# A change to a kernel

A Trainium2 kernel in raw Bass. Each change is traced through the code before it is run; then its result is given, and at the end why.

## The inputs

From the reference program:

~~~python
D_MODEL = 1024
BATCH = 1
SEQ = 256
DEPTH = 2
N_MIXERS = 4
ALPHA = (2.0 * DEPTH) ** 0.25
BETA = (8.0 * DEPTH) ** -0.25
LN_EPS = 1e-5
NEG_INF = -1e30
TINY = 1e-30
ROPE_THETA = 10000.0
MLSTM_HEADS = 8
MLSTM_QK_DIM = D_MODEL // MLSTM_HEADS // 2
MLSTM_V_DIM = D_MODEL // MLSTM_HEADS
MLSTM_CONV = 4
MLSTM_CHUNK = 64
NSA_HEADS = 16
NSA_KV_HEADS = 4
NSA_HEAD_DIM = D_MODEL // NSA_HEADS
CMP_STRIDE = 16
CMP_BLK = 2 * CMP_STRIDE
SEL_BLK = 64
N_SEL = 16
NSA_WINDOW = 512
NSA_QB = 32
FORCE_SCORE = 1e4
DIL_HEADS = 16
DIL_HEAD_DIM = D_MODEL // DIL_HEADS
DIL_GROUPS = ((128, 1), (512, 4), (2048, 16))
POOL_WINDOWS = (2, 4, 8, 16)
POOL_GROUP = D_MODEL // len(POOL_WINDOWS)
N_EXPERTS = 64
TOP_K = 8
N_EXPERT_GROUPS = 8
TOPK_GROUPS = 4
EXPERT_FF = 256
SHARED_FF = 256
ROUTED_SCALE = 2.5
ROW_BLK = 128
PLE_DIM = 256
kernel_name = "hybrid_mlstm_nsa_dilated_pool_moe"
~~~

The reference program's inputs, by name, type and shape:

~~~text
x: float32 [1, 256, 1024]
p: float32 [2, 1, 256, 256]
ln_g: float32 [2, 2, 1024]
ln_b: float32 [2, 2, 1024]
mlstm_w_in: float32 [1, 1024, 3088]
mlstm_conv: float32 [1, 4, 1024]
mlstm_ig_bias: float32 [1, 8]
mlstm_fg_bias: float32 [1, 8]
mlstm_norm_g: float32 [1, 1024]
mlstm_w_out: float32 [1, 1024, 1024]
nsa_w_in: float32 [1, 1024, 2608]
nsa_cmp_pos_k: float32 [1, 32, 64]
nsa_cmp_pos_v: float32 [1, 32, 64]
nsa_cmp_wk: float32 [1, 32, 64, 64]
nsa_cmp_wv: float32 [1, 32, 64, 64]
nsa_w_out: float32 [1, 1024, 1024]
dil_w_in: float32 [0, 1024, 7168]
dil_w_out: float32 [0, 1024, 1024]
pool_w: float32 [0, 4, 256, 256]
pool_scale: float32 [0, 1024]
router_w: float32 [2, 1024, 64]
router_bias: float32 [2, 64]
exp_w_gate: float32 [2, 64, 1024, 256]
exp_w_up: float32 [2, 64, 1024, 256]
exp_w_down: float32 [2, 64, 256, 1024]
sh_w_gate: float32 [2, 1024, 256]
sh_w_up: float32 [2, 1024, 256]
sh_w_down: float32 [2, 256, 1024]
ple_w: float32 [2, 256, 1024]
ple_gate_w: float32 [2, 1024, 1024]
~~~

## The kernel

This version passes the check below. Parts that the changes do not touch are left out, as marked.

~~~python
from contextlib import ExitStack
import numpy as np
import concourse.bass as bass
from concourse import mybir
F32 = mybir.dt.float32
BF16 = mybir.dt.bfloat16
I32 = mybir.dt.int32
ALU = mybir.AluOpType
ACT = mybir.ActivationFunctionType
AX = mybir.AxisListType
P = 128
D = 1024
T = 256
NT = T // P
KD = D // P
# ... lines 16 to 19 left out
MH, MDK, MDV, MCONV = 8, 64, 128, 4
NH, NG, NDH = 16, 4, 64
NJ = NH // NG
CSTR, CBLK = 16, 32
NCMP = T // CSTR - 1
# ... lines 25 to 27 left out
SLOT = 2048
RING = 12
EPB = 4
CAP = 64
NBLK = T // CAP
# ... lines 33 to 37 left out
    before = [("xT", g) for g in range(4)] + ["logits", "pT", "sh_gate", "sh_up", "xgL", "xgH", "rank"]
    after = [("pw", q) for q in range(4)]
    return [(layer, g) for g in before], [(layer, g) for g in after]
def mlstm_groups():
    heads = [("S", 0)]
    for h in range(MH):
        heads += ([("S", h + 1)] if h + 1 < MH else []) + [("num", h)]
    return ([("x0T", g) for g in range(4)] + ["gates", "convT"] + [("qk", g) for g in range(4)] + ["gateT"]
            + [("B", g) for g in range(4)] + [("v", g) for g in range(4)] + [("o", g) for g in range(4)]
            + heads + [("mT", g) for g in range(4)])
def nsa_groups():
    units = []
    for w in range(NPAIR + 1):
# ... lines 51 to 58 stand in the diff
LOOP_GROUPS = len(BODY_GROUPS)
N_BODIES = NE // EPB
AT, LOOP_AT = {}, []
_n = 0
for _layer, _mixer in enumerate((mlstm_groups(), nsa_groups())):
    _before, _after = tail_groups(_layer)
    for _g in [(_layer, g) for g in _mixer] + _before:
# ... lines 66 to 74 left out
PIECE_LOOP, PIECE_MIX, PIECE_OUT, PIECE_SH, PIECE_PLE = [], [], [], [], []
_n = 0
for _layer in range(DEPTH):
    PIECE_MIX.append(_n)
    _n += PIECES_MIX[_layer]
    PIECE_OUT.append(_n)
    _n += 4
    PIECE_SH.append(_n)
    _n += 3
    PIECE_LOOP.append(_n)
    _n += LOOP_PIECES * N_BODIES
# ... lines 86 to 92 stand in the diff
USED = {}
_rows = 0
ROWS_BEFORE_LOOP = []
for _layer in range(DEPTH):
    _names = ([("qk", g) for g in range(4)] + [("v", g) for g in range(4)] + [("o", g) for g in range(4)] if _layer == 0
              else ["q0", "q1", "q2", "q3", "kc", "vc", "ks", "vs", "kw", "vw"])
    for _j, _g in enumerate(_names):
        USED[PIECE_MIX[_layer] + _j] = ("bank", AT[(_layer, _g)])
    for _j in range(4):
        _rows += 1
        USED[PIECE_OUT[_layer] + _j] = ("rows", _rows)
# ... lines 104 to 106 left out
    USED[PIECE_SH[_layer] + 2] = ("rows", _rows)
    ROWS_BEFORE_LOOP.append(_rows)
    for _i in range(N_BODIES):
        for _j, (_kind, _e) in enumerate(BODY):
# ... lines 111 to 113 left out
    for _j in range(1, 4):
        _rows += 1
        USED[PIECE_PLE[_layer] + _j] = ("rows", _rows)
    USED[PIECE_PLE[_layer] + 4] = ("pg", 4 * (_layer + 1))
CONST_COLS = {}
def constants():
    parts = []
    def add(name, a):
        a = np.asarray(a, np.float32).reshape(P, -1)
        at = sum(x.shape[1] for x in parts)
# ... lines 124 to 141 left out
    half = NDH // 2
# ... lines 143 to 168 left out
        self.eng, self.sem, self.n = eng, semaphore, {}
    def step(self, ins, semaphore=None):
        s = semaphore or self.sem
        self.n[str(s)] = n = self.n.get(str(s), 0) + 1
        ins.then_inc(s, 1)
        self.eng.wait_ge(s, n)
def build(nc, a, out):
    ctx = ExitStack()
    with ctx:
        def sb(name, shape, dt=F32):
            return ctx.enter_context(nc.sbuf_tensor(name, shape, dt))
        sems = {}
        def sem(name):
            if name not in sems:
                sems[name] = ctx.enter_context(nc.semaphore(name))
            return sems[name]
        ring = sb("ring", [P, RING, SLOT])
# ... lines 186 to 190 left out
        bufC = sb("bufC", [P, 2048])
# ... lines 192 to 200 left out
        pT = sb("pT", [P, 2, T])
# ... lines 202 to 224 left out
        conv_in = sb("conv_in", [32, P])
        conv_w = sb("conv_w", [P, 32])
        gbias = sb("gbias", [MH, 2])
        gtok = sb("gtok", [P, 4, MH])
        den2 = sb("den2", [P, 2])
        hmv = sb("hmv", [P, NT, MH, 2])
        hst = sb("hst", [P, 6])
# ... lines 232 to 238 stand in the diff
        nden = sb("nden", [P, NT, NH])
        nmax = sb("nmax", [P, 2, 2, NT])
        ident_bf = sb("ident_bf", [P, P], BF16)
        later_bf = sb("later_bf", [P, P], BF16)
        acc = ctx.enter_context(nc.psum_tensor("acc", [P, NT, D], F32))
        work = [ctx.enter_context(nc.psum_tensor(f"work{b}", [P, 512], F32)) for b in range(NB_WORK)]
        def cst(name):
# ... lines 246 to 248 left out
        landed = [sem(f"landed{s}") for s in range(RING)]
# ... lines 250 to 255 left out
        more = [{n: sem(f"more_{n}{layer}") for n in ("hot", "xg", "xg_read", "gu", "silu", "hid", "turn", "turn_read", "y", "y_read", "own")} for layer in range(DEPTH)]
# ... lines 257 to 267 left out
        def loop_read(eng, layer, g, i, last_body=False):
            b, use = loop_bank(layer, g)
            eng.wait_ge(bank_free[b], i * loop_uses + (use + 1 - (loop_uses if last_body else 0)))
        def full(ins, g):
            return ins.then_inc(bank_full[AT[g] % NB_WORK], 1)
        def wait_full(eng, g):
            eng.wait_ge(bank_full[AT[g] % NB_WORK], AT[g] // NB_WORK + 1)
            return work[AT[g] % NB_WORK]
        def free(ins, g):
            return ins.then_inc(bank_free[AT[g] % NB_WORK], 1)
        def wait_free(pe, g):
            if AT[g] >= NB_WORK:
                pe.wait_ge(bank_free[AT[g] % NB_WORK], AT[g] // NB_WORK)
            return work[AT[g] % NB_WORK]
        def wait_read(eng, g):
            eng.wait_ge(bank_free[AT[g] % NB_WORK], AT[g] // NB_WORK + 1)
        qk = bufA[:].rearrange("p (c t) -> p c t", c=8)
        v_aug = bufB[:].rearrange("p (t h e) -> p t h e", t=NT, h=MH)
        sig_o = bufC[:].rearrange("p (t c) -> p t c", t=NT)
# ... lines 287 to 289 left out
        mixT = bufA[:].rearrange("p (k t) -> p k t", k=KD)
        z_flat = z[:].rearrange("p t c -> p (t c)")
        silu_flat = silu[:].rearrange("p b c -> p (b c)")
        hid_flat = hid[:].rearrange("p b c -> p (b c)")
        def decay(h):
            if h < 5:
                return z_flat[:, 384 * h:384 * (h + 1)]
            if h < 7:
                return silu_flat[:, 384 * (h - 5):384 * (h - 4)]
            return hid_flat[:, 0:384]
        pt_m = [hid_flat[:, 384:768], cw_b[:].rearrange("p e t -> p (e t)")[:, 0:384]]
        cmp_w = [z_flat.rearrange("p (l e) -> p l e", e=NDH), bufD[:].rearrange("p (l e) -> p l e", e=NDH)]
# ... lines 302 to 310 stand in the diff
        vrep = cw_b[:].rearrange("p e t -> p (e t)")[:, 256:512]
        v_blk = z_flat[:, 1024:2048].rearrange("p (g j e) -> p g j e", g=NG, j=NJ)
        pcT = bufD[:, 1024:2048].rearrange("p (t g c) -> p t g c", t=NT, g=NG)
        u_p = [v[:, 0:768].rearrange("p (i c) -> p i c", i=2) for v in (silu_flat, z_flat)]
        u_pT = [bufD[:, lo:lo + 768].rearrange("p (i c) -> p i c", i=2) for lo in (0, 1024)]
        def pair_heads(w):
            half, j = w % 8 // 4, w % 4
            return [(2 * half + i) * NJ + j for i in range(2)]
        def head_rows(h):
            g = h // NJ
            return slice((g % 2) * NDH, (g % 2 + 1) * NDH), g // 2, (g // 2) * NJ + h % NJ
        x_part = [bufA[:].bitcast(BF16).rearrange("p (s t d) -> p s t d", s=2, t=NT)[:, s] for s in range(2)]
        x_part.append(bufC[:].bitcast(BF16).rearrange("p (s t d) -> p s t d", s=2, t=NT)[:, 0])
# ... lines 324 to 327 left out
        turned_e = [hid[:, pair, :] for pair in range(2)]
        block = ctx.enter_context(nc.Block())
        @block.sync
        def _(sp):
            def col(w, lo):
                return w.rearrange("(p k) n -> p k n", k=KD)[:, :, lo:lo + 256]
            def row(w, j, k=KD):
                return w.rearrange("(p k) n -> p k n", k=k)[:, 2 * j:2 * j + 2, :]
            def wait_slot(n, i=0):
                if n >= RING:
                    how, at = USED[n - RING]
                    if how == "rows":
                        sp.wait_ge(rows_used, at)
                    elif how == "pg":
                        sp.wait_ge(sem("pg_full"), at)
                    else:
                        sp.wait_ge(bank_full[at % NB_WORK], i * (LOOP_GROUPS // NB_WORK) + (at // NB_WORK + 1))
            def load(n, src):
                wait_slot(n)
                dst = ring[:, n % RING, :].rearrange("p (k n) -> p k n", k=src.shape[1])
                sp.dma_start(dst, src).then_inc(landed[n % RING], 16)
            sp.dma_start(x[:, 0], a["x"][0, 0:P]).then_inc(sem("ld_x0"), 16)
            sp.dma_start(const[:, 0:P], a["consts"][:, 0:P]).then_inc(sem("ld_ident"), 16)
            sp.dma_start(x[:, 1], a["x"][0, P:T]).then_inc(sem("ld_x1"), 16)
            for layer in range(DEPTH):
                w_in = a["mlstm_w_in" if layer == 0 else "nsa_w_in"][0]
                w_out = a["mlstm_w_out" if layer == 0 else "nsa_w_out"][0]
                n0 = PIECE_MIX[layer]
                for j in range(PIECES_MIX[layer]):
                    if layer == 1 and j < 4:
                        wait_slot(n0 + j)
                        dst = ring[:, (n0 + j) % RING, :].rearrange("p (k c g n) -> p k c g n", k=KD, c=2, g=2)
                        for c in range(2):
                            for par in range(2):
                                lo = ((2 * (j // 2) + par) * NJ + (j % 2) * 2 + c) * NDH
                                src = w_in.rearrange("(p k) n -> p k n", k=KD)[:, :, lo:lo + NDH]
                                sp.dma_start(dst[:, :, c, par, :], src).then_inc(landed[(n0 + j) % RING], 16)
# ... lines 365 to 371 stand in the diff
                n0 = PIECE_LOOP[layer]
                exp_w = {k: a[n][layer] for k, n in (("g", "exp_w_gate"), ("u", "exp_w_up"), ("d", "exp_w_down"))}
                for j, (kind, e) in enumerate(BODY):
                    wait_slot(n0 + j)
                    src = exp_w[kind][e].rearrange("(p k) n -> p (k n)", p=P)
                    sp.dma_start(ring[:, (n0 + j) % RING, :], src).then_inc(landed[(n0 + j) % RING], 16)
                with sp.Fori(0, N_BODIES - 1) as i:
                    for j, (kind, e) in enumerate(BODY):
                        wait_slot(n0 + LOOP_PIECES + j, i)
                        src = exp_w[kind][bass.ds(i * EPB + (EPB + e), 1)].rearrange("a (p k) n -> p (a k n)", p=P)
                        sp.dma_start(ring[:, (n0 + j) % RING, :], src).then_inc(landed[(n0 + j) % RING], 16)
                n0 = PIECE_PLE[layer]
                load(n0, row(a["ple_w"][layer], 0, 2))
                for j in range(4):
                    load(n0 + 1 + j, row(a["ple_gate_w"][layer], j))
# ... lines 387 to 389 left out
                sp.wait_ge(more_done[layer], 1)
                with sp.Fori(0, MORE // MORE_RUN) as run:
                    first_id = sp.value_load(more_i[0:1, bass.ds(run * MORE_RUN, 1)], min_val=0, max_val=NE * NBLK - 1)
                    with sp.If(first_id > 0):
                        with sp.Fori(0, MORE_RUN) as at:
                            m = run * MORE_RUN + at
                            block_id = sp.value_load(more_i[0:1, bass.ds(m, 1)], min_val=0, max_val=NE * NBLK - 1)
                            with sp.If(block_id > 0):
                                sp.wait_ge(more_done[layer], m + 1)
                                for j, kind in enumerate("gud"):
                                    src = exp_w[kind][bass.ds(block_id // NBLK, 1)].rearrange("a (p k) n -> p (a k n)", p=P)
                                    sp.dma_start(ring[:, (n0 + j) % RING, :], src).then_inc(more_landed[layer][j], 16)
                sp.wait_ge(sem("experts_done"), layer + 1)
            for t in range(NT):
                sp.wait_ge(sem("ple_done"), NT * (DEPTH - 1) + t + 1)
                sp.dma_start(out[0, t * P:(t + 1) * P], x[:, t]).then_inc(sem("stored"), 16)
            sp.wait_ge(sem("stored"), 16 * NT)
        @block.gpsimd
        def _(pool):
# ... lines 409 to 416 left out
            for layer in range(DEPTH):
# ... lines 418 to 421 left out
                if layer == 1:
                    wait_read(pool, (0, "gates"))
                    pool.dma_start(wgates[:], in_w[1][:, :, 2560:2608]).then_inc(sem("ld_gw"), 16)
                    for i, n in enumerate(("nsa_cmp_pos_k", "nsa_cmp_pos_v")):
                        for par in range(2):
                            pool.dma_start(pos_in[:, i, par * NDH:(par + 1) * NDH], a[n][0]).then_inc(sem("ld_pos"), 16)
                    pool.wait_ge(sem("ple_done"), NT)
                    for i, n in enumerate(("nsa_cmp_wk", "nsa_cmp_wv")):
                        for par in range(2):
                            dst = cmp_w[i][par * NDH:(par + 1) * NDH]
                            pool.dma_start(dst, a[n][0].rearrange("l d e -> d l e")).then_inc(sem("ld_cmpw"), 16)
# ... lines 433 to 449 left out
        def _(pe):
            mm = nc.tensor.matmul
# ... lines 452 to 458 left out
            def transposes(layer, name, src, ready):
                for t in range(NT):
                    pe.wait_ge(*ready[t])
                    groups = [(layer, (name, 2 * t + half)) for half in range(2)]
                    for g, last in zip(groups, turn_tile([wait_free(pe, g) for g in groups], src, t)):
                        full(last, g)
            def piece(n):
                pe.wait_ge(landed[n % RING], landed_value(n))
                return ring[:, n % RING, :]
            def proj_T(layer, name, n, interleaved=False):
                w = piece(n).rearrange("p (k c) -> p k c", k=KD)
                ps = wait_free(pe, (layer, name))
                for c in range(2):
                    cols = slice(c, None, 2) if interleaved else slice(c * P, (c + 1) * P)
# ... lines 473 to 490 left out
            def mlstm():
# ... lines 492 to 525 left out
                def scores(h):
                    rows, tile = slice((h % 2) * MDK, (h % 2 + 1) * MDK), h // 2
# ... lines 528 to 532 left out
                for h in range(MH):
# ... lines 534 to 540 left out
                    pt = pt_m[h % 2]
# ... lines 542 to 549 left out
            def nsa():
# ... lines 551 to 588 left out
                banks = [wait_free(pe, (1, f"cmp{par}")) for par in range(2)]
                for i in range(2):
                    for l in range(CBLK):
                        half, at = l // CSTR, l % CSTR
                        lo = at + half * CSTR
                        for par in range(2):
                            rows = slice(par * NDH, (par + 1) * NDH)
                            src = kp[rows, i, half, :, lo:lo + (NCMP - 1) * CSTR + 1:CSTR]
                            dst = banks[par][rows, i * 32:i * 32 + 2 * NCMP].rearrange("p (g c) -> p g c", g=2)
                            last = mm(dst, cmp_w[i][rows, l, :], src, start=(l == 0), stop=(l == CBLK - 1))
                            if i == 1 and l == CBLK - 1:
                                full(last, (1, f"cmp{par}"))
                for par in range(2):
                    wait_read(pe, (1, f"cmp{par}"))
                ps = wait_free(pe, (1, "kcrot"))
                full(mm(ps[:, 0:32], cst("rot"), kc_raw[:].rearrange("p g c -> p (g c)"), start=True, stop=True), (1, "kcrot"))
                ps = wait_free(pe, (1, "vcT"))
                for g in range(2):
                    last = nc.tensor.transpose(ps[:, g * P:(g + 1) * P], vrep_in[:, g].rearrange("p r c -> p (r c)"), ident)
# ... lines 608 to 621 stand in the diff
                    ps = wait_free(pe, (1, ("pcT", t)))
                    for g in range(NG):
                        last = nc.tensor.transpose(ps[:, g * P:(g + 1) * P], pcs[:, t, g, :], ident)
                    full(last, (1, ("pcT", t)))
# ... lines 626 to 636 stand in the diff
                    for q0, n in ((0, P), (P, T)):
                        for ps, (rows, pair, tile) in zip(banks, heads):
                            mm(ps[:, q0:q0 + n], qk[rows, tile, q0:q0 + P], kT_sw[rows, w // 8, pair, 0:n], start=True, stop=False)
                        for i, ps in enumerate(banks):
                            last = mm(ps[:, q0 + n - P:q0 + n], ident_bf[:], later_bf[:], start=False, stop=True)
                            if q0:
# ... lines 643 to 665 stand in the diff
                    if w:
                        pair_turn(w - 1)
# ... lines 668 to 676 stand in the diff
                transposes(layer, "xT", x[:], [(sem("ln_done"), NT * 2 * layer + t + 1) for t in range(NT)])
                for g in range(4):
                    wait_read(pe, (layer, ("xT", g)))
                pe.wait_ge(sem("ld_router"), 32 * (layer + 1))
                ps = wait_free(pe, (layer, "logits"))
                for t in range(NT):
                    for k in range(KD):
                        last = mm(ps[:, t * NE:(t + 1) * NE], xT[:, k, t * P:(t + 1) * P], router[:, k, :], start=(k == 0), stop=(k == KD - 1))
                full(last, (layer, "logits"))
# ... lines 686 to 691 left out
                full(last, (layer, "pT"))
# ... lines 693 to 701 left out
                mm(ps[:, 0:NE], cst("earlier"), cand[:, 0, :], start=True, stop=True)
                mm(ps[:, NE:2 * NE], cst("ones"), cand[:, 0, :], start=True, stop=False)
                mm(ps[:, NE:2 * NE], cst("earlier"), cand[:, 1, :], start=False, stop=True)
                mm(ps[:, 2 * NE:3 * NE], cst("ones"), cand[:, 0, :], start=True, stop=False)
                last = mm(ps[:, 2 * NE:3 * NE], cst("ones"), cand[:, 1, :], start=False, stop=True)
                full(last, (layer, "rank"))
                def gather(banks, n_slots):
                    per = KD // len(banks)
                    last = []
                    for k in range(KD):
                        dst = banks[k // per][:, (k % per) * n_slots:(k % per + 1) * n_slots]
# ... lines 713 to 733 left out
                def turn_weighted(ps, n_slots):
                    for t in range(NT):
                        src = weighted_1h[:, t].rearrange("p b c -> p (b c)")[:, 0:n_slots]
# ... lines 737 to 748 left out
                def scatter_half(turned, n_slots, half):
                    for t in range(NT):
                        src = turned[0:n_slots, 2 * P + t * P:2 * P + (t + 1) * P]
# ... lines 752 to 756 left out
                banks = [wait_free(pe, (layer, n)) for n in ("xgL", "xgH")]
# ... lines 758 to 760 left out
                with pe.Fori(0, N_BODIES) as i:
                    def loop_piece(kind, e):
                        n = n0 + BODY.index((kind, e))
                        pe.wait_ge(landed[n % RING], i * 16 + landed_value(n))
# ... lines 765 to 767 left out
                    def loop_gather(pair, n):
                        pe.wait_ge(sem("hot_ready"), i * 2 + (layer * (NE // 2 + 1) + n))
                        banks = [loop_wait_free(pe, layer, (g, pair), i) for g in ("xgL", "xgH")]
                        for g, last in zip(("xgL", "xgH"), gather(banks, 2 * CAP)):
                            loop_fills(last, (g, pair))
                    def loop_gate_up(pair):
                        w = [[loop_piece(k, 2 * pair + b) for k in "gu"] for b in range(2)]
                        ps = loop_wait_free(pe, layer, ("gu", pair), i)
# ... lines 776 to 778 left out
                    def loop_turn(pair):
                        pe.wait_ge(sem("weighted_ready"), i * 2 + (layer * (NE // 2 + 1) + pair + 1))
                        loop_read(pe, layer, ("gu", pair), i)
                        ps = loop_wait_free(pe, layer, ("turn", pair), i)
                        turn_hidden(ps)
                        loop_fills(turn_weighted(ps, 2 * CAP), ("turn", pair))
                    def loop_down(pair):
                        loop_read(pe, layer, ("turn", pair), i)
                        w = [loop_piece("d", 2 * pair + b) for b in range(2)]
                        banks = [loop_wait_free(pe, layer, ("y", pair, half), i) for half in range(2)]
# ... lines 789 to 843 left out
                for who in ("act", "dve"):
                    pe.wait_ge(sem("xT2_read_" + who), 2 * (layer + 1))
# ... lines 846 to 861 left out
        def _(act):
            af = nc.scalar.activation
            chain = Chain(act, sem("act_step"))
            def copies_T(layer, name, dst):
                for half in range(2):
                    ps = wait_full(act, (layer, (name, half)))
                    free(nc.scalar.copy(dst[:, 4 * half:4 * half + 4, 0:P], ps[:, :].rearrange("p (k c) -> p k c", k=4)), (layer, (name, half)))
            def mlstm():
# ... lines 870 to 875 left out
                for g in range(4):
                    wait_read(act, (0, ("qk", g)))
# ... lines 878 to 882 left out
                for g in range(4):
                    ps = wait_full(act, (0, ("v", g)))
                    src = ps[:, :].rearrange("p (t h e) -> p t h e", t=NT, h=2)
# ... lines 886 to 888 left out
                for g in range(4):
                    ps = wait_full(act, (0, ("o", g)))
                    src = ps[:, :].rearrange("p (t c) -> p t c", t=NT)
# ... lines 892 to 899 left out
            def nsa():
                copies_T(1, "x1T", xT)
                ps = wait_full(act, (1, "g"))
                free(af(gsig[:].rearrange("p t h c -> p t (h c)"), ps[:, 0:96].rearrange("p (t c) -> p t c", t=NT), ACT.Sigmoid), (1, "g"))
                for n, name in enumerate(("q0", "q1", "q2", "q3", "ks", "kw")):
# ... lines 905 to 907 left out
                    free(nc.scalar.copy(silu[:, n % 2, :], ps[:, :]), (1, name))
                    if name in ("ks", "kw"):
                        v = "vs" if name == "ks" else "vw"
                        ps = wait_full(act, (1, v))
                        free(nc.scalar.copy(v_sw[:, name == "kw"].rearrange("p t c -> p (t c)"), ps[:, :]), (1, v))
                act.wait_ge(sem("cs_ready"), 1)
                af(cs_s[:, :, :, 0:NCMP], cs_s[:, :, :, 0:NCMP], ACT.Exp, scale=NDH ** -0.5).then_inc(sem("cs_exp"), 1)
                for t in range(NT):
                    ps = wait_full(act, (1, ("pcT", t)))
                    free(nc.scalar.copy(pcT[:, t].rearrange("p g c -> p (g c)"), ps[:, :]), (1, ("pcT", t)))
                def turned(w):
                    ps = wait_full(act, (1, ("UT", w, 0)))
                    if w >= 2:
                        act.wait_ge(sem("u_pv"), 2 * (w - 2) + 1)
                    free(nc.scalar.copy(u_pT[w % 2][:, 0], ps[:, 0:384]), (1, ("UT", w, 0)))
                for w in range(NPAIR):
                    for i, h in enumerate(pair_heads(w)):
                        act.wait_ge(sem("u_max"), 2 * w + i + 1)
                        if w >= 2:
                            wait_full(act, (1, ("UT", w - 2, i)))
                        ps, p = wait_full(act, (1, ("US", w, i))), u_p[w % 2][:, i]
                        af(p[:, 0:P], ps[:, 0:P], ACT.Exp, scale=NDH ** -0.5, bias=nmax[:, w % 2, i, 0:1], accum_out=nden[:, 0, h:h + 1])
                        free(af(p[:, P:P + T], ps[:, P:P + T], ACT.Exp, scale=NDH ** -0.5, bias=nmax[:, w % 2, i, 1:2],
                                accum_out=nden[:, 1, h:h + 1]), (1, ("US", w, i)))
# ... lines 932 to 938 stand in the diff
                nc.scalar.copy(x_part[0], x[:]).then_inc(sem("x_part"), 1)
                ps = wait_full(act, (layer, "logits"))
                free(af(score[:].rearrange("p t e -> p (t e)"), ps[:, 0:NT * NE], ACT.Sigmoid), (layer, "logits"))
                for s in range(1, 3):
                    act.wait_ge(sem("x_rest"), 2 * layer + s)
                    nc.scalar.copy(x_part[s], x_rest).then_inc(sem("x_part"), 1)
                ps = wait_full(act, (layer, "sh_gate"))
                free(af(silu[:, 1, :], ps[:, :], ACT.Silu), (layer, "sh_gate"))
                ps = wait_full(act, (layer, "xgL"))
                free(nc.scalar.copy(xg[:, 0:4, :].rearrange("p k c -> p (k c)"), ps[:, :]), (layer, "xgL"))
                with act.Fori(0, N_BODIES) as i:
                    def read(ins, g):
                        ins.then_inc(bank_free[loop_bank(layer, g)[0]], 1)
                    def copied(g, dst):
                        ps = loop_full(act, layer, g, i)
                        read(nc.scalar.copy(dst, ps[:, :]), g)
                    def gate(pair):
                        ps = loop_full(act, layer, ("gu", pair), i)
# ... lines 957 to 968 left out
                with act.Fori(0, MORE // MORE_RUN) as run:
                    first_id = act.value_load(more_i[0:1, bass.ds(run * MORE_RUN, 1)], min_val=0, max_val=NE * NBLK - 1)
                    with act.If(first_id > 0):
                        with act.Fori(0, MORE_RUN) as at:
                            m = run * MORE_RUN + at
                            block_id = act.value_load(more_i[0:1, bass.ds(m, 1)], min_val=0, max_val=NE * NBLK - 1)
                            with act.If(block_id > 0):
                                act.wait_ge(s["xg"], m + 1)
                                nc.scalar.copy(xg[:, :, 0:CAP], work[0][:, :].rearrange("p (k c) -> p k c", k=KD)).then_inc(s["xg_read"], 1)
# ... lines 978 to 980 left out
                for half in range(2):
                    act.wait_ge(sem("xT2_full"), 4 * layer + half + 1)
                    src = acc[:, 0, half * 512:(half + 1) * 512].rearrange("p (k c) -> p k c", k=4)
                    nc.scalar.copy(xT[:, 4 * half:4 * half + 4, 0:P], src).then_inc(sem("xT2_read_act"), 1)
                for q in range(4):
                    act.wait_ge(sem("pg_full"), 4 * layer + q + 1)
                    c = slice((q % 2) * 512, (q % 2 + 1) * 512)
                    af(sig_o[:, q // 2, c], acc[:, q // 2, c], ACT.Sigmoid).then_inc(sem("sig_ready"), 1)
# ... lines 989 to 995 left out
        def _(dve):
            chain = Chain(dve, sem("dve_step"))
            step = chain.step
            copy, ts, tt, stt = nc.vector.tensor_copy, nc.vector.tensor_scalar, nc.vector.tensor_tensor, nc.vector.scalar_tensor_tensor
            def copies_T(layer, name, dst):
                for half in range(2):
                    g = (layer, (name, 2 + half))
                    ps = wait_full(dve, g)
                    free(copy(dst[:, 4 * half:4 * half + 4, P:T], ps[:, :].rearrange("p (k c) -> p k c", k=4)), g)
            def mlstm():
# ... lines 1006 to 1014 left out
                stt(gbuf[:, 2, :], gbuf[:, 1, :], -1.0, gbuf[:, 1, :], ALU.mult, ALU.max).then_inc(sem("gabs"), 1)
# ... lines 1016 to 1021 left out
                ts(gbuf[:, 5, :], gbuf[:, 5, :], -1.0, None, ALU.mult).then_inc(sem("gneg"), 1)
# ... lines 1023 to 1025 left out
                for g in range(4):
                    ps = wait_full(dve, (0, ("qk", g)))
                    for c in range(2):
                        ch = 2 * g + c
                        y, src = qk[:, ch, :], ps[:, c * T:(c + 1) * T]
# ... lines 1031 to 1069 left out
                ts(hmv[:, :, :, 1], hmv[:, :, :, 1], EPS, None, ALU.add).then_inc(sem("hvar"), 1)
# ... lines 1071 to 1082 left out
                for t in range(NT):
                    tt(hm_flat[:, t, :], hm_flat[:, t, :], sig_o[:, t, :], ALU.mult).then_inc(sem("mix_ready"), 1)
                copies_T(0, "mT", mixT)
            iota_pair = cst("iota").unsqueeze(1).unsqueeze(1).to_broadcast([P, NT, 2, CAP])
            def norm(n):
# ... lines 1088 to 1092 left out
                for t in range(NT):
                    step(stt(z[:, t, :], x[:, t, :], ALPHA, acc[:, t, :], ALU.mult, ALU.add), sem("acc_read") if t == NT - 1 else None)
# ... lines 1095 to 1098 left out
                    ts(lnmv[:, t, 1:2], lnmv[:, t, 1:2], EPS, None, ALU.add).then_inc(sem("ln_var"), 1)
                dve.wait_ge(sem("ld_ln"), 32 * n)
                for t in range(NT):
# ... lines 1102 to 1104 left out
                    step(stt(x[:, t, :], z[:, t, :], lnmv[:, t, 1:2], ln_p[:, 1, :], ALU.mult, ALU.add), sem("ln_done"))
# ... lines 1106 to 1165 left out
            def make_weighted(first):
                weight = cw[:, :, bass.ds(first, 2)].unsqueeze(3).to_broadcast([P, NT, 2, CAP])
                tt(weighted_1h[:], onehot[:], weight, ALU.mult).then_inc(sem("weighted_ready"), 1)
            def nsa():
# ... lines 1170 to 1177 left out
                def rope(n, name, dst):
                    ps = wait_full(dve, (1, name))
                    raw = silu[:, n % 2, :].rearrange("p (c t) -> p c t", c=2)
                    tmp = hid[:, n % 2, :].rearrange("p (c t) -> p c t", c=2)
# ... lines 1182 to 1186 left out
                def with_positions(i, name):
                    ps = wait_full(dve, (1, name))
                    for half in range(2):
                        for g in range(2):
                            src = ps[:, g * T:(g + 1) * T].rearrange("p (c l) -> p c l", l=CSTR)
                            pos = posT[:, i, half * CSTR:(half + 1) * CSTR].unsqueeze(1).to_broadcast([P, T // CSTR, CSTR])
                            last = tt(kp[:, i, half, g, :].rearrange("p (c l) -> p c l", l=CSTR), src, pos, ALU.add)
                    free(last, (1, name))
                rope(0, "rq0", qk[:, 0:2, :])
                rope(1, "rq1", qk[:, 2:4, :])
                rope(2, "rq2", qk[:, 4:6, :])
                with_positions(0, "kc")
                rope(3, "rq3", qk[:, 6:8, :])
# ... lines 1200 to 1202 left out
                step(nc.vector.memset(kc_raw[:], 0.0))
                step(nc.vector.memset(vrep_in[:], 0.0))
                step(nc.vector.memset(silu[:], 0.0))
                for par in range(2):
                    rows = slice(par * NDH, (par + 1) * NDH)
                    ps = wait_full(dve, (1, f"cmp{par}"))
                    copy(kc_raw[rows, :, 0:NCMP], ps[rows, 0:2 * NCMP].rearrange("p (g c) -> p g c", g=2))
                    for g in range(2):
                        v = ps[rows, 32 + g * NCMP:32 + (g + 1) * NCMP].unsqueeze(1).to_broadcast([NDH, 4, NCMP])
                        last = copy(vrep_in[rows, g, :, 0:NCMP], v)
                    free(last, (1, f"cmp{par}"))
                    wait_read(dve, (1, f"cmp{par}"))
                ps = wait_full(dve, (1, "kcrot"))
                cc = cst("cos_c").unsqueeze(1).to_broadcast([P, 2, 16])
# ... lines 1217 to 1224 stand in the diff
                    for j in range(NJ):
                        rows = slice(32 * j, 32 * (j + 1))
                        last = copy(v_blk[rows, g, j, :], ps[rows, g * NDH:(g + 1) * NDH])
                free(last, (1, "vcT"))
# ... lines 1229 to 1243 stand in the diff
                step(last, sem("cs_ready"))
                dve.wait_ge(sem("cs_exp"), 1)
                for t in range(NT):
                    mk = mmul[:, t, 0:NCMP].unsqueeze(1).to_broadcast([P, NH, NCMP])
                    last = tt(cs_s[:, t, :, 0:NCMP], cs_s[:, t, :, 0:NCMP], mk, ALU.mult)
                step(last)
# ... lines 1250 to 1284 stand in the diff
                        dve.wait_ge(sem("u_pv"), 2 * (w - 2) + 2)
                    free(copy(u_pT[w % 2][:, 1], ps[:, 0:384]), (1, ("UT", w, 1)))
                for w in range(NPAIR):
                    for i in range(2):
                        ps = wait_full(dve, (1, ("US", w, i)))
                        m = nmax[:, w % 2, i]
                        if w >= 2:
                            wait_read(dve, (1, ("US", w - 2, i)))
                        nc.vector.reduce_max(m[:, 0:1], ps[:, 0:P], axis=AX.X, negate=True)
                        step(nc.vector.reduce_max(m[:, 1:2], ps[:, P:P + T], axis=AX.X, negate=True))
# ... lines 1295 to 1305 stand in the diff
                free(copy(pT[:].rearrange("p k t -> p (k t)"), ps[:, :]), (layer, "pT"))
                choose(layer)
                ps = wait_full(dve, (layer, "sh_up"))
                wait_read(dve, (layer, "sh_gate"))
                free(tt(hid[:, 1, :], silu[:, 1, :], ps[:, :], ALU.mult), (layer, "sh_up"))
                assign_slots(layer)
                hot0 = layer * (NE // 2 + 1)
# ... lines 1313 to 1315 left out
                free(copy(xg[:, 4:8, :].rearrange("p k c -> p (k c)"), ps[:, :]), (layer, "xgH"))
                with dve.Fori(0, N_BODIES) as i:
                    def read(ins, g):
                        ins.then_inc(bank_free[loop_bank(layer, g)[0]], 1)
                    def hidden(pair):
                        ps = loop_full(dve, layer, ("gu", pair), i)
                        dve.wait_ge(sem("silu_ready"), i * 2 + (layer * (NE // 2) + pair + 1))
                        read(tt(hid_e, sil_e, ps[:, FF:2 * FF], ALU.mult), ("gu", pair))
                    def copied(g, dst):
                        ps = loop_full(dve, layer, g, i)
                        read(copy(dst, ps[:, :]), g)
# ... lines 1327 to 1345 left out
                with dve.Fori(0, MORE // MORE_RUN) as run:
                    first_id = dve.value_load(more_i[0:1, bass.ds(run * MORE_RUN, 1)], min_val=0, max_val=NE * NBLK - 1)
                    with dve.If(first_id > 0):
                        with dve.Fori(0, MORE_RUN) as at:
                            m = run * MORE_RUN + at
                            block_id = dve.value_load(more_i[0:1, bass.ds(m, 1)], min_val=0, max_val=NE * NBLK - 1)
                            with dve.If(block_id > 0):
# ... lines 1353 to 1358 left out
                                tt(onehot[:, :, 0, :], iota, shifted[:].unsqueeze(2).to_broadcast([P, NT, CAP]), ALU.is_equal).then_inc(s["own"], 1)
                                dve.wait_ge(s["own"], m * 2 + 2)
                                weight = cw[:, :, bass.ds(e, 1)].to_broadcast([P, NT, CAP])
                                tt(weighted_1h[:, :, 0, :], onehot[:, :, 0, :], weight, ALU.mult).then_inc(s["hot"], 1)
                                dve.wait_ge(s["gu"], m + 1)
                                dve.wait_ge(s["silu"], m + 1)
                                tt(hid_e[0:CAP], sil_e[0:CAP], work[1][0:CAP, FF:2 * FF], ALU.mult).then_inc(s["hid"], 1)
# ... lines 1366 to 1368 left out
                                copy(turned_e[0][0:CAP, 2 * P:4 * P], work[2][0:CAP, 2 * P:4 * P]).then_inc(s["turn_read"], 1)
                                dve.wait_ge(s["y"], m + 1)
                                copy(y_sb[0:CAP, 0:512], work[3][0:CAP, :])
                                copy(y_sb[0:CAP, 512:1024], work[0][0:CAP, :]).then_inc(s["y_read"], 1)
                norm(2 * layer + 2)
                for half in range(2):
                    dve.wait_ge(sem("xT2_full"), 4 * layer + 2 + half + 1)
                    src = acc[:, 1, half * 512:(half + 1) * 512].rearrange("p (k c) -> p k c", k=4)
                    copy(xT[:, 4 * half:4 * half + 4, P:T], src).then_inc(sem("xT2_read_dve"), 1)
# ... lines 1378 to 1411 left out
~~~

## The check

Each version is built for the chip and then run in the instruction-level simulator with its race detector on. The run must end, and the outputs must be finite and agree with the reference within bounds. A version can fail by a data race, a semaphore race, a deadlock, NaN or inf, wrong values, a read of memory that it has not written, or a refusal by the build. The simulator fills memory that was never written with NaN and refuses most reads of bytes that still belong to an earlier tile. The race detector takes semaphore waits and drains, with what follows from them, as order. Queue order serves between TensorE's matmuls and transposes, except in the row-tile case below; on another engine it does not order a compute instruction's write after an earlier compute instruction's read, whatever the distance. It also counts as data races, when nothing orders them, two engines on one PSUM bank and 32-partition quadrant, reads included; two matmuls from different row tiles of one tiling mode into one bank and quadrant; and two Pool instructions in which different Q7 cores both read or both write the same 16 partitions, the cores being counted from each operand's start partition. A wait on an engine's compute instruction covers its earlier compute instructions. Most reads of SBUF or PSUM bytes last written under another tensor's name are refused, padding included.

## Change 1, to the kernel above

~~~diff
--- before.py
+++ after.py
@@ -51,8 +51,7 @@
         units += ([("US", w, 0), ("US", w, 1)] if w < NPAIR else []) + ([("UT", w - 1, 0), ("UT", w - 1, 1)] if w else [])
     return ([("x1T", g) for g in range(4)] + ["g", "pos"]
             + ["q0", "q1", "rq0", "q2", "rq1", "q3", "rq2", "kc", "rq3", "vc", "ks", "vs", "rks", "kw", "vw", "rkw"]
-            + ["cmp0", "cmp1", "kcrot", "vcT"] + [("cs", t, par) for t in range(NT) for par in range(2)]
-            + [("pcT", 0), ("pcT", 1)] + units + [("nT", g) for g in range(4)])
+            + ["cmp0", "cmp1", "kcrot", "vcT", ("cs", 0), ("cs", 1), ("pcT", 0), ("pcT", 1)] + units)
 NPAIR = NH
 BODY_GROUPS = [("gu", 0), ("xgL", 1), ("xgH", 1), ("turn", 0), ("gu", 1), ("y", 0, 0), ("y", 0, 1),
                ("turn", 1), ("y", 1, 0), ("xgL", 0), ("xgH", 0), ("y", 1, 1)]
@@ -86,7 +85,7 @@
     PIECE_PLE.append(_n)
     _n += 5
 def landed_value(n):
-    extra = sum(3 for m in range(PIECE_MIX[1], PIECE_MIX[1] + 4) if m <= n and m % RING == n % RING)
+    extra = sum(3 for first in (PIECE_MIX[1], PIECE_OUT[1]) for m in range(first, first + 4) if m <= n and m % RING == n % RING)
     return 16 * (n // RING + 1 + extra)
 MORE_PIECE = [n + 5 for n in PIECE_PLE]
 BODY = [(k, e) for pair in range(2) for e in (2 * pair, 2 * pair + 1) for k in "gu"] + [("d", e) for e in range(EPB)]
@@ -232,7 +231,8 @@
         pos_in = sb("pos_in", [CBLK, 2, P])
         posT = sb("posT", [P, 2, CBLK])
         kc_raw = sb("kc_raw", [P, 2, 16])
-        kcT = sb("kcT", [P, 2, 16])
+        kc_rot = sb("kc_rot", [P, 2, 16])
+        kcT = sb("kcT", [P, 2, 2, 16])
         kc_t = sb("kc_t", [P, 2, 16])
         gsig = sb("gsig", [P, NT, NH, 3])
         cst16 = sb("cst16", [P, NT, NH])
@@ -302,9 +302,7 @@
         kp = bufC[:].rearrange("p (v half g t) -> p v half g t", v=2, half=2, g=2)
         kT_sw = bufB[:, 0:1024].rearrange("p (s g t) -> p s g t", s=2, g=2)
         v_sw = bufB[:, 1024:2048].rearrange("p (s t c) -> p s t c", s=2, t=NT)
-        o_flat = bufC[:].rearrange("p (t c) -> p t c", t=NT)
-        o_v = bufC[:].rearrange("p (t h e) -> p t h e", t=NT, h=NH)
-        acc_h = acc[:].rearrange("p t (h e) -> p t h e", h=NH)
+        acc_pair = acc[:].rearrange("p t (w q) -> p (t w) q", q=T)
         cs_s = hid_flat[:, 0:512].rearrange("p (t h c) -> p t h c", t=NT, h=NH)
         cs_p = silu_flat.rearrange("p (t h c) -> p t h c", t=NT, h=NH)
         vrep_in = cw_b[:].rearrange("p e t -> p (e t)")[:, 0:256].rearrange("p (g r c) -> p g r c", g=2, r=4)
@@ -365,7 +363,15 @@
                     else:
                         load(n0 + j, col(w_in, 256 * j))
                 for j in range(4):
-                    load(PIECE_OUT[layer] + j, row(w_out, j))
+                    if layer == 0:
+                        load(PIECE_OUT[0] + j, row(w_out, j))
+                        continue
+                    n = PIECE_OUT[1] + j
+                    wait_slot(n)
+                    for c in range(2):
+                        for i, h in enumerate(pair_heads(2 * j + c)):
+                            dst = ring[i * NDH:(i + 1) * NDH, n % RING, c * D:(c + 1) * D]
+                            sp.dma_start(dst, w_out[h * NDH:(h + 1) * NDH, :]).then_inc(landed[n % RING], 16)
                 load(PIECE_SH[layer], col(a["sh_w_gate"][layer], 0))
                 load(PIECE_SH[layer] + 1, col(a["sh_w_up"][layer], 0))
                 load(PIECE_SH[layer] + 2, row(a["sh_w_down"][layer], 0, 2))
@@ -608,14 +614,10 @@
                 full(last, (1, "vcT"))
                 pe.wait_ge(sem("kc_ready"), 1)
                 for t in range(NT):
-                    banks = [wait_free(pe, (1, ("cs", t, par))) for par in range(2)]
-                    for i in range(NH // 2):
-                        for par in range(2):
-                            h = (2 * (i // NJ) + par) * NJ + i % NJ
-                            rows, pair, tile = head_rows(h)
-                            last = mm(banks[par][:, i * 16:i * 16 + NCMP], qk[rows, tile, t * P:(t + 1) * P], kcT[rows, pair, 0:NCMP], start=True, stop=True)
-                            if i == NH // 2 - 1:
-                                full(last, (1, ("cs", t, par)))
+                    ps = wait_free(pe, (1, ("cs", t)))
+                    for w in range(NH // 2):
+                        last = mm(ps[:, w * 32:(w + 1) * 32], qk[:, w, t * P:(t + 1) * P], kcT[:, w // 4].rearrange("p i c -> p (i c)"), start=True, stop=True)
+                    full(last, (1, ("cs", t)))
                 pe.wait_ge(sem("pc_ready"), 1)
                 pcs = silu_flat.rearrange("p (t g c) -> p t g c", t=NT, g=NG)
                 for t in range(NT):
@@ -626,11 +628,11 @@
                 wait_read(pe, (1, "vcT"))
                 for t in range(NT):
                     wait_read(pe, (1, ("pcT", t)))
-                for half in range(2):
-                    for g in range(2 * half, 2 * half + 2):
-                        for t in range(NT):
-                            last = mm(acc[:, t, g * 256:(g + 1) * 256], pcT[:, t, g, :], v_blk[:, g].rearrange("p j e -> p (j e)"), start=True, stop=True)
-                    last.then_inc(sem("pv_half"), 1)
+                def to_output(w, i, q, stationary, moving, first=False):
+                    return mm(acc_pair[i * NDH:(i + 1) * NDH, w % 8, q], stationary, moving, start=(first and w % 2 == 0), stop=True, skip_group_check=True)
+                for w in range(8):
+                    for i, h in enumerate(pair_heads(w)):
+                        to_output(w, i, slice(0, T), v_blk[:, h // NJ, h % NJ, :], pcT[:, :, h // NJ, :], first=True)
                 def pair_scores(w):
                     heads = [head_rows(h) for h in pair_heads(w)]
                     banks = [wait_free(pe, (1, ("US", w, i))) for i in range(2)]
@@ -643,23 +645,19 @@
                                 full(last, (1, ("US", w, i)))
                 def pair_turn(w):
                     for i in range(2):
-                        wait_read(pe, (1, ("US", w, i)))
+                        pe.wait_ge(sem("u_scaled"), 2 * w + i + 1)
                         ps = wait_free(pe, (1, ("UT", w, i)))
                         for c in range(3):
                             last = nc.tensor.transpose(ps[:, c * P:(c + 1) * P], u_p[w % 2][:, i, c * P:(c + 1) * P], ident)
                         full(last, (1, ("UT", w, i)))
                 def pair_values(w):
-                    br = w // 8
-                    if w % 4 == 0:
-                        pe.wait_ge(sem("o_half"), 2 * br + w % 8 // 4 + 1)
-                    for i, h in enumerate(pair_heads(w)):
-                        g = h // NJ
+                    for i in range(2):
                         wait_read(pe, (1, ("UT", w, i)))
-                        pt, vv = u_pT[w % 2][:, i], v_sw[:, br, :, g * NDH:(g + 1) * NDH]
-                        mm(acc_h[:, 0, h, :], pt[:, 0:P], vv[:, 0, :], start=True, stop=True)
-                        mm(acc_h[:, 1, h, :], pt[:, P:T], vv[:, 0, :], start=True, stop=False)
-                        last = mm(acc_h[:, 1, h, :], pt[:, T:T + P], vv[:, 1, :], start=False, stop=True)
-                        last.then_inc(sem("u_pv"), 1)
+                    parts = [(u_pT[w % 2][:, i], v_sw[:, w // 8, :, h // NJ * NDH:(h // NJ + 1) * NDH]) for i, h in enumerate(pair_heads(w))]
+                    for i, (pt, vv) in enumerate(parts):
+                        to_output(w, i, slice(0, T), vv[:, 0, :], pt[:, 0:T])
+                    for i, (pt, vv) in enumerate(parts):
+                        to_output(w, i, slice(P, T), vv[:, 1, :], pt[:, T:T + P]).then_inc(sem("u_pv"), 1)
                 for w in range(NPAIR + 1):
                     if w < NPAIR:
                         pair_scores(w)
@@ -668,9 +666,8 @@
                         if w > 1:
                             pair_values(w - 2)
                 pair_values(NPAIR - 1)
-                transposes(1, "nT", o_flat, [(sem("o_done"), t + 1) for t in range(NT)])
-                for g in range(4):
-                    wait_read(pe, (1, ("nT", g)))
+                for who in ("act", "dve"):
+                    pe.wait_ge(sem("oT_read_" + who), 2)
                 for j in range(4):
                     rows_to_acc(mixT, PIECE_OUT[1] + j, j, j == 0, j == 3)
             def tail(layer):
@@ -932,7 +929,9 @@
                     if w:
                         turned(w - 1)
                 turned(NPAIR - 1)
-                copies_T(1, "nT", mixT)
+                for half in range(2):
+                    act.wait_ge(sem("u_pv"), 2 * (8 + 4 * half + 2))
+                    nc.scalar.copy(mixT[:, 4 * half:4 * half + 2], acc_pair[:, 4 * half:4 * half + 2]).then_inc(sem("oT_read_act"), 1)
             def tail(layer):
                 copies_T(layer, "xT", xT)
                 act.wait_ge(sem("ln_done"), NT * (2 * layer + 1))
@@ -1217,8 +1216,12 @@
                 sc = cst("sin_c").unsqueeze(1).to_broadcast([P, 2, 16])
                 free(tt(kc_t[:], ps[:, 0:32].rearrange("p (g c) -> p g c", g=2), sc, ALU.mult), (1, "kcrot"))
                 wait_read(dve, (1, "kcrot"))
-                step(tt(kcT[:], kc_raw[:], cc, ALU.mult))
-                tt(kcT[:], kcT[:], kc_t[:], ALU.add).then_inc(sem("kc_ready"), 1)
+                tt(kc_rot[:], kc_raw[:], cc, ALU.mult)
+                step(nc.vector.memset(kcT[:], 0.0))
+                for i in range(2):
+                    rows = slice(i * NDH, (i + 1) * NDH)
+                    last = tt(kcT[rows, :, i, :], kc_rot[rows], kc_t[rows], ALU.add)
+                last.then_inc(sem("kc_ready"), 1)
                 step(nc.vector.memset(v_blk[:], 0.0))
                 ps = wait_full(dve, (1, "vcT"))
                 for g in range(NG):
@@ -1229,15 +1232,15 @@
                 madd = cst("cmask_add").rearrange("p (t c) -> p t c", t=NT)
                 mmul = cst("cmask_mul").rearrange("p (t c) -> p t c", t=NT)
                 for t in range(NT):
-                    for par in range(2):
-                        ps = wait_full(dve, (1, ("cs", t, par)))
-                        for pair in range(2):
-                            h = (2 * pair + par) * NJ
-                            src = ps[:, pair * 64:(pair + 1) * 64].rearrange("p (j c) -> p j c", j=NJ)[:, :, 0:NCMP]
+                    ps = wait_full(dve, (1, ("cs", t)))
+                    src = ps[:, 0:256].rearrange("p (half j i c) -> p half i j c", half=2, j=NJ, i=2)
+                    for half in range(2):
+                        for i in range(2):
+                            h = (2 * half + i) * NJ
                             mk = madd[:, t, 0:NCMP].unsqueeze(1).to_broadcast([P, NJ, NCMP])
-                            last = tt(cs_s[:, t, h:h + NJ, 0:NCMP], src, mk, ALU.add)
-                        free(last, (1, ("cs", t, par)))
-                        wait_read(dve, (1, ("cs", t, par)))
+                            last = tt(cs_s[:, t, h:h + NJ, 0:NCMP], src[:, half, i, :, 0:NCMP], mk, ALU.add)
+                    free(last, (1, ("cs", t)))
+                    wait_read(dve, (1, ("cs", t)))
                 step(nc.vector.reduce_max(cst16[:], cs_s[:, :, :, 0:NCMP], axis=AX.X))
                 for t in range(NT):
                     last = tt(cs_s[:, t, :, 0:NCMP], cs_s[:, t, :, 0:NCMP], cst16[:, t, :].unsqueeze(2).to_broadcast([P, NH, NCMP]), ALU.subtract)
@@ -1250,35 +1253,10 @@
                 step(nc.vector.reduce_sum(cst16[:], cs_s[:, :, :, 0:NCMP], axis=AX.X))
                 step(ts(cst16[:], cst16[:], 1e-30, None, ALU.max))
                 step(nc.vector.reciprocal(cst16[:], cst16[:]))
+                step(tt(cst16[:], cst16[:], gsig[:, :, :, 0], ALU.mult))
                 for t in range(NT):
                     last = tt(cs_p[:, t, :, 0:NCMP], cs_s[:, t, :, 0:NCMP], cst16[:, t, :].unsqueeze(2).to_broadcast([P, NH, NCMP]), ALU.mult)
                 last.then_inc(sem("pc_ready"), 1)
-                def gather_half(br, half, tile_done=None):
-                    hs = slice(8 * half, 8 * half + 8)
-                    if br == 0:
-                        dve.wait_ge(sem("pv_half"), half + 1)
-                    else:
-                        dve.wait_ge(sem("u_pv"), NH * (br - 1) + 8 * (half + 1))
-                    for t in range(NT):
-                        if br == 0:
-                            s = gsig[:, t, hs, 0]
-                        else:
-                            step(nc.vector.reciprocal(nden[:, t, hs], nden[:, t, hs]))
-                            step(tt(cst16[:, t, hs], nden[:, t, hs], gsig[:, t, hs, br], ALU.mult))
-                            s = cst16[:, t, hs]
-                        s = s.unsqueeze(2).to_broadcast([P, 8, NDH])
-                        if br == 0:
-                            last = tt(o_v[:, t, hs, :], acc_h[:, t, hs, :], s, ALU.mult)
-                        else:
-                            tmp = hid_flat[:, 0:512].rearrange("p (h e) -> p h e", h=8)
-                            step(tt(tmp, acc_h[:, t, hs, :], s, ALU.mult))
-                            last = tt(o_v[:, t, hs, :], o_v[:, t, hs, :], tmp, ALU.add)
-                        step(last, tile_done or (sem("o_half") if t == NT - 1 else None))
-                gather_half(0, 0)
-                gather_half(0, 1)
-                dve.wait_ge(sem("pv_half"), 2)
-                for t in range(NT):
-                    wait_full(dve, (1, ("pcT", t)))
                 def turned(w):
                     ps = wait_full(dve, (1, ("UT", w, 1)))
                     if w >= 2:
@@ -1295,11 +1273,17 @@
                         ts(m, m, NDH ** -0.5, None, ALU.mult).then_inc(sem("u_max"), 1)
                     if w:
                         turned(w - 1)
-                    if w >= 5 and (w - 5) % 4 == 0:
-                        gather_half(1 + (w - 5) // 8, (w - 5) // 4 % 2)
+                    for i, h in enumerate(pair_heads(w)):
+                        wait_read(dve, (1, ("US", w, i)))
+                        p = u_p[w % 2][:, i]
+                        step(nc.vector.reciprocal(nden[:, :, h], nden[:, :, h]))
+                        for t, cols in enumerate((slice(0, P), slice(P, P + T))):
+                            last = ts(p[:, cols], p[:, cols], nden[:, t, h:h + 1], gsig[:, t, h, w // 8 + 1:w // 8 + 2], ALU.mult, ALU.mult)
+                        last.then_inc(sem("u_scaled"), 1)
                 turned(NPAIR - 1)
-                gather_half(2, 1, sem("o_done"))
-                copies_T(1, "nT", mixT)
+                for half in range(2):
+                    dve.wait_ge(sem("u_pv"), 2 * (8 + 4 * half + 4))
+                    copy(mixT[:, 4 * half + 2:4 * half + 4], acc_pair[:, 4 * half + 2:4 * half + 4]).then_inc(sem("oT_read_dve"), 1)
             def tail(layer):
                 copies_T(layer, "xT", xT)
                 ps = wait_full(dve, (layer, "pT"))
~~~

### Trace

1. Hunks in order.
 - Group list: four `cs` groups become two, four `nT` groups go. 100 layer-1 mixer groups become 94.
 - `landed_value`: three extra increments also for the four `PIECE_OUT[1]` pieces.
 - SBUF: `kc_rot` added, `kcT` becomes [P,2,2,16].
 - Views: `o_flat`, `o_v`, `acc_h` go; `acc_pair` is added.
 - SP: output weights of layer 1 arrive head by head, four DMAs a slot.
 - PE: `cs` matmuls use 128 rows; `to_output` writes transposed heads in `acc`; `pair_turn` waits on `u_scaled`; `pair_values` is rewritten; `oT_read_*` waits replace the transposes.
 - ACT: copies `acc_pair` to `mixT`.
 - DVE: block `kcT`, `cs` reads, gate folded into `cst16`, `gather_half` removed, scaling of `u_p`, `mixT` copies.

2. Groups. PE asks for `("cs",0)`, `("cs",1)`, `("pcT",0)`, `("pcT",1)`, then the units, the same order as the list. The literal `work[3]` and the four banks of `acc` (2*1024*4 bytes = 8 KiB) fit NB_WORK = 4. Mixer groups fall by 6, so banks shift by 2 in layer 1. With 54 groups before layer 0's loop, 12 per body and 4 after, the old loop starts had residues 2 and 1; the new layer-1 residue is 3. `loop_bank` and the entry to the MORE section are left out; the printed waits on `bank_full` and `bank_free` go through `AT`, `LOOP_AT` or `loop_bank`, with 12 divisible by 4.

3. Weights. Does `landed` count right? Piece n = PIECE_OUT[1]+j gets 2*2 DMAs of 16 = 64, against the usual 16: three extra, which `landed_value` adds for every later n on that slot. The four pieces sit in different slots. The wait is for the full sum, so a mixture of partial completions of the four cannot meet it, and `wait_slot(n)` precedes them. Destination [64,1024] matches source `w_out[h*64:(h+1)*64, :]`. Pair 2j+c lies in half c at partitions 64i, and `mixT[:, 2j+c]` must hold the same head there. `rows_to_acc` is left out, but `row(w, j)` gives it chunks 2j and 2j+1 in that layout.

4. `kcT`. `kc_rot` is written, then `step(memset(kcT))` waits; that wait covers the earlier write. `kc_t` is covered by `wait_read(dve, kcrot)`. The two adds fill [rows i, :, i, :], all operands on the same 64 partitions. The rest stays zero. Column 15 is zero because `kc_raw` was cleared. `kc_ready` on the last add covers the first. Growth is 256 bytes a partition.

5. `cs` matmul. For pair w, `head_rows` gives tile (g//2)*4+j = w and rows 64i; for w=5: half 1, j 1, heads 9 and 13, tile 5, rows 0 and 64. `kcT[:, 1]` has block i for columns 16i. So columns 32w+16i hold head i's scores. DVE's `(half j i c)` view over 256 columns reads half 1, j 1, at 160, which is 32*5. Heads `h:h+NJ` with h=(2*half+i)*4 agree. The 128-row operand needs all of `qk`; the ropes precede `kc_ready` on DVE.

6. Compressed output. `acc_pair[:, w]` is 256 columns, half a bank: bank w//2. `start` is set only for even w. w=0,i=0 clears quadrants 0-1 of bank 0; w=0,i=1 clears quadrants 2-3. The PSUM page of the Trainium skill says the clearing covers the written quadrants only, so the second does not disturb the first. w=1 finds clear bits and overwrites. Later calls have `first=False` and accumulate, through w=15 (w%8=7, bank 3). Every K is 128, so there are no differing row tiles. Values: `v_blk[:, g, j, :]` is zero outside rows 32j..32j+31, so it picks head j from `pcT`. The moving operand is [128,2,128] and the output [64,256]: 256 elements each, but the ranks differ, while the `cmp` code rearranges its destination to match. At the hardware level each operand has its own pattern with equal counts; whether the builder compares shapes is not printed, and the Trainium skill does not say. What `skip_group_check` switches off is likewise not printed.

7. Values of a pair. `pt[:, 0:T]` holds key tile 0 for queries 0..255, and `pt[:, T:T+P]` key tile 1 for queries 128..255. The two calls write columns 0..255 and add to 128..255. `u_pv` rises by 2 a pair, on the last use of each i. For w=2, ACT waits for 1, when pair 0's i=0 part is read; DVE waits for 2.

8. Scaling. Does DVE read `u_p` before ACT writes it? `wait_read(dve, US w i)` is met by the second activation, covering the first and both `nden` sums. The reciprocal is stepped. Each `ts` takes two fp32 [P,1] scalars; branch index w//8+1 is 1 or 2. `u_scaled` reaches 2w+i+1 and PE waits exactly that. ACT rewrites `u_p[w%2]` at w+2 after UT(w,i) is full, hence after DVE's scaling and PE's read. `nden` for the same head is rewritten at w+8 after `u_max`, which DVE raises later than its use. `gsig` was written by ACT earlier than anything waited on; for `cst16`, `cs_exp` covers it. Closed.

9. Removed waits on DVE. The first `u_p[0]` write overlays `pcs` in `silu`. ACT itself waited both `pcT` groups full before, so PE's transposes have read it. `u_pT[1]` (bufD 1024..1791) overlays `pcT`, read by the compressed matmuls. ACT and DVE write it only after UT(1,i) is full, which follows those matmuls on PE and covers them. `u_p[1]` is z 0..767 and `v_blk` z 1024..2047: disjoint.

10. Deadlock. PE at trip w: scores(w), turn(w-1), values(w-2). turn(w-1) needs DVE scaling of w-1, which follows DVE `turned(w-2)`, needing UT(w-2,1), filled in PE trip w-1. Scaling also needs ACT's exp of w-1, which needs `u_max` (raised before DVE waits) and UT(w-3,i). Middle trip w=8: turn(7) wants `u_scaled` 15 and 16; DVE at 7 needs UT(6,1), done in trip 7. Last: turn(15), values(14), values(15), while ACT and DVE run `turned(15)` first. No cycle.

11. `mixT` copies. Pairs 8,9 end at `u_pv` 20, pairs 10,11 at 24, 12,13 at 28, 14,15 at 32. ACT waits 20 and 28 and reads banks 0 and 2; DVE waits 24 and 32 and reads banks 1 and 3. PE at that stage writes only bank 3 (pairs 14, 15), which DVE reads after 32. The two engines never share a bank. `mixT` overlays `qk` in bufA; both engines passed UT(15,·) full, after the last scores. PE waits `oT_read_act` 2 and `oT_read_dve` 2 before `rows_to_acc` overwrites `acc`. Closed.

12. Numerics. Normalising and gating before the transpose gives the same sum of three branches. `cst16` now carries gate 0 only into `cs_p`, read only by the `pcT` path printed.

13. Weighing. No fault follows from the printed lines. The riskiest new access is the accumulation of three branches in shared banks of `acc`, closed by `start=(first and w % 2 == 0)` with quadrant-wise clearing; the copies out are closed by the `u_pv` thresholds. What remains is the builder's view of the [128,2,128] moving operand against a flat output, and the left-out loop lines under the shifted banks. Forecast: the version passes.

Verdict before the run: it passes the check (chance of passing: 80 in 100).

### Result

The version passed the check.

## Why change 1 passed

A near version failed with a data race:

~~~text
PsumBankConflict: PSUM bank conflict (core 0): PE WRITE(acc) and the earlier PE WRITE(acc) both use PSUM bank 0, partitions 0-31, and nothing orders them: the earlier instruction is PE instruction #4014 and engine PE is only synchronized with PE instructions through #4013. PSUM collision: two Tensor Engine matmuls from different row tiles (stationary operands at SBUF partitions 0 and 32, tiling mode 32x64) write the same PSUM bank quadrant (partitions 0-63 and 0-63) without ordering. The PE array runs different row tiles of one tiling mode concurrently; on trn2 this is NRT error 1004 (PSUM_COLLISION) at 4 or more fp32 columns per matmul and silently wrong sums at 1-2 columns.
[cut]
~~~

From that version to this one:

~~~diff
--- before.py
+++ after.py
@@ -308,5 +308,5 @@
         vrep_in = cw_b[:].rearrange("p e t -> p (e t)")[:, 0:256].rearrange("p (g r c) -> p g r c", g=2, r=4)
         vrep = cw_b[:].rearrange("p e t -> p (e t)")[:, 256:512]
-        v_cmp = z_flat[:, 1024:1024 + NG * NDH]
+        v_blk = z_flat[:, 1024:2048].rearrange("p (g j e) -> p g j e", g=NG, j=NJ)
         pcT = bufD[:, 1024:2048].rearrange("p (t g c) -> p t g c", t=NT, g=NG)
         u_p = [v[:, 0:768].rearrange("p (i c) -> p i c", i=2) for v in (silu_flat, z_flat)]
@@ -633,6 +633,5 @@
                 for w in range(8):
                     for i, h in enumerate(pair_heads(w)):
-                        g, rows = h // NJ, slice(32 * (h % NJ), 32 * (h % NJ + 1))
-                        to_output(w, i, slice(0, T), v_cmp[rows, g * NDH:(g + 1) * NDH], pcT[rows, :, g, :], first=True)
+                        to_output(w, i, slice(0, T), v_blk[:, h // NJ, h % NJ, :], pcT[:, :, h // NJ, :], first=True)
                 def pair_scores(w):
                     heads = [head_rows(h) for h in pair_heads(w)]
@@ -1224,6 +1223,11 @@
                     last = tt(kcT[rows, :, i, :], kc_rot[rows], kc_t[rows], ALU.add)
                 last.then_inc(sem("kc_ready"), 1)
+                step(nc.vector.memset(v_blk[:], 0.0))
                 ps = wait_full(dve, (1, "vcT"))
-                free(copy(v_cmp, ps[:, 0:NG * NDH]), (1, "vcT"))
+                for g in range(NG):
+                    for j in range(NJ):
+                        rows = slice(32 * j, 32 * (j + 1))
+                        last = copy(v_blk[rows, g, j, :], ps[rows, g * NDH:(g + 1) * NDH])
+                free(last, (1, "vcT"))
                 madd = cst("cmask_add").rearrange("p (t c) -> p t c", t=NT)
                 mmul = cst("cmask_mul").rearrange("p (t c) -> p t c", t=NT)
~~~

The easiest break was the compressed branch. `to_output` puts pairs w=0 and w=1 into the two halves of PSUM bank 0, on partitions 0-63 for i=0. The near version took `v_cmp[rows, ...]` and `pcT[rows, :, g, :]` with `rows` starting at `32 * (h % NJ)`. Pair 0 then ran from SBUF partition 0 and pair 1 from 32. The message names bank 0, stationary partitions 0 and 32, mode 32x64 and output partitions 0-63, so the two matmuls are likely w=0, i=0 and w=1, i=0.

The rule is in the message, the stated check and the Trainium skill's PSUM page: different row tiles of one tiling mode may not write one bank and quadrant unordered, and queue order does not serve there.

This version passes `v_blk[:, h // NJ, h % NJ, :]` and `pcT[:, :, h // NJ, :]`, both over all 128 partitions. One row tile is left, so queue order holds. `step(nc.vector.memset(v_blk[:], 0.0))` and the copies into `v_blk[rows, g, j, :]` make the rows of other heads add zero.

Sharing a bank also keeps its sums: `start=(first and w % 2 == 0)` clears only on the even pair, per written quadrants; the odd pair's first call finds its bits clear and overwrites, and the calls of the later branches accumulate.

The trace in hindsight. Step 6 decided it: "Every K is 128, so there are no differing row tiles", with `v_blk` zero outside the head's rows. The near run bears out that reason. Recounted: 94 groups, residue 3, 256 bytes of growth, `u_pv` thresholds 20, 24, 28 and 32. The pass settles, for this check, step 6's doubt about the [128,2,128] moving operand against the flat output and about `skip_group_check`. It also settles, for the simulator, step 2's left-out `loop_bank` and MORE entry under the shifted banks, and step 3's reliance on the left-out `rows_to_acc` layout. Behaviour on a chip: not run.

To carry over. When a change makes small-K matmuls of several heads share a PSUM bank and quadrant, list each stationary operand's start partition and row count. Queue order protects them when they are one row tile, as with full 128-row operands padded with written zeros.
